# A change to a kernel

A Trainium2 kernel in raw Bass. Each change is traced through the code before it is run; then its result is given, and at the end why.

## The inputs

From the reference program:

~~~python
D_MODEL = 1024
BATCH = 1
SEQ = 256
DEPTH = 2
N_MIXERS = 2
PLE_DIM = 256
FFN_HIDDEN = ((8 * D_MODEL // 3 + 255) // 256) * 256
DA_HEADS = 8
DA_HEAD_DIM = D_MODEL // (2 * DA_HEADS)
Q_BLOCK = 128
NA_HEADS = 16
NA_HEAD_DIM = D_MODEL // NA_HEADS
GRID_W = 64
NA_KR = 8
NA_KC = 16
NORM_EPS = 1e-6
SUBLN_EPS = 1e-5
DEPTH_2 = 1
N_META = 16
D_MIX = D_MODEL
HEAD_DIM = 64
D_ATTN = D_MIX // 2
N_ATTN_HEADS = D_ATTN // HEAD_DIM
D_CONV = D_MIX - D_ATTN
N_CONV_GROUPS = D_CONV // HEAD_DIM
CONV_WIDTH = 3
D_FF = 4 * D_MODEL
EPS = 1e-5
NEG_INF = -1e30
D_IN_PROJ = 3 * D_ATTN + N_ATTN_HEADS + 3 * D_CONV
_drawn_inputs = setup_inputs
def setup_inputs(seed=0):
    out = dict(first_inputs(seed))
    for name, value in second_inputs(seed + 1).items():
        if name != "x":
            out[name + "_2"] = value
    return out
def setup_inputs(seed=0):
    import zlib
    import numpy as np
    out = dict(_drawn_inputs(seed))
    spreads = {}
    factors = {'norm_ple': 4.416,
     'da_lambda_k1': 8.0,
     'da_lambda_q2': 8.0,
     'out_norm_g_2': 3.834,
     'norm_mlp_g_2': 3.586,
     'final_norm_g_2': 2.697}
    for name, (base, spread) in spreads.items():
        noise = np.random.default_rng([zlib.crc32(name.encode()), seed]).standard_normal(out[name].shape)
        drawn = base * np.exp(spread * noise) if base else spread * noise
        out[name] = __import__('jax').numpy.asarray(drawn.astype(out[name].dtype))
    for name, factor in factors.items():
        out[name] = (out[name] * factor).astype(out[name].dtype)
    return out
~~~

## The kernel

This version passes the check below. Parts that the changes do not touch are left out, as marked.

~~~python
import math
from contextlib import ExitStack
import concourse.bass as bass
from concourse import mybir
ALU = mybir.AluOpType
ACT = mybir.ActivationFunctionType
F32 = mybir.dt.float32
F32R = mybir.dt.float32r
I32 = mybir.dt.int32
AX_X = mybir.AxisListType.X
P = 128
D = 1024
S = 256
TB = S // P
META = 16
T = META + S
# ... lines 17 to 30 left out
MASKED = -1e30
# ... lines 32 to 46 left out
def two_blocks_kernel(nc, t, out):
    ctx = ExitStack()
    with ctx:
        def sb(name, shape, dt=F32):
# ... lines 51 to 166 left out
        bank = [ctx.enter_context(nc.psum_tensor(f"bank{i}", [P, 512], F32)) for i in range(8)]
# ... lines 168 to 235 left out
        for n in NORMS:
# ... lines 237 to 239 left out
            elif n != "mix2":
# ... lines 241 to 246 left out
        ATT = [(l, i) for l in range(3) for i in range(8 if l == 1 else 16)]
# ... lines 248 to 271 left out
        scored = Order(sem("scored"), ATT)
        shifted = Order(sem("shifted"), ATT)
# ... lines 274 to 372 left out
            eng.wait_ge(s_used, u + 1)
        def wait(eng, order, *key):
            eng.wait_ge(order.sem, order.nth(*key))
        def split_count(u):
            return 4 * (u + 1) if u < PIECED else u + 1 + 3 * PIECED
        def hl_2(k):
            at = KD * XP * (k // 2 % 2) + KD * XP // 2 * (k // 4) + 2 * S * (k % 2)
            return x_hl[:, at:at + 2 * S]
        def turned_2(v, b, c):
            half = x_hl[:, :].rearrange("p (a r) -> p a r", a=2)[:, :, KD * XP // 2 * c:KD * XP // 2 * c + 4 * S]
            return half.rearrange("p a (k v s) -> p a k v s", k=2, v=2)[:, :, :, v, b * P:(b + 1) * P]
        def first_bank(c, k):
            return bank[((6, 7, 2, 3), (4, 5, 6, 7))[c][k]][:, 0:S]
        def turn_bank(name, b, c):
            if name == "att0" and c == 0:
                return bank[2 * b]
            return bank[6 + b]
        def up_bank(j, b):
            return bank[2 * b] if j == 0 else bank[4 + b]
        def wide_bank(m):
            return bank[(6, 7, 4, 5)[m]][:, :]
        def pp_bank(b, n):
            return bank[4 + n] if b == 0 else bank[2 * n]
# ... lines 396 to 403 stand in the diff
            part, c = part_of_slot(slot)
            return first[part, l, c] + (LEAD[slot] if l == 0 and slot < len(LEAD) else 4)
        def part_bank(part, c):
            return bank[(PARTS.index((part, c)) + 1) % 4]
        GROUP = (4, 4, 8)
        o_hold = hn[:, 1, :].rearrange("p (n c) -> p n c", n=2)
        def value_bank(n):
            return bank[4] if n == 3 else bank[7]
        STEPS_2 = [[], [0], [1, 2]] + [[s] for s in range(3, 19)] + [[]] * 8
        PROB_2 = (0, 256, 640, 896)
        def prob_2(s, n):
            flat = prob[:, :, :].rearrange("p a b -> p (a b)")
            return flat[:, PROB_2[s % 4]:PROB_2[s % 4] + n]
        def unit_of_slot(slot):
            return first["in", "v"] + 1 if slot < 3 else first["in", "c"] + (slot - 3) // 4
        def head_rows(half):
            return slice(64 * half, 64 * half + 64)
        def cu_bank(m):
            return bank[(m + 3) % 4]
        block = ctx.enter_context(nc.Block())
        @block.sync
        def _(sp):
# ... lines 426 to 457 left out
        def _(pool):
# ... lines 459 to 471 left out
            nc.gpsimd.affine_select(out=ident[:, :], in_=ident[:, :], compare_op=ALU.not_equal, fill=1.0, base=0,
# ... lines 473 to 481 left out
            for par in range(2):
                for y in range(2):
# ... lines 484 to 486 left out
                    link(nc.gpsimd.affine_select(out=low, in_=low, compare_op=ALU.is_ge, fill=MASKED,
                                                 base=(35, 3, 3, -29)[n], pattern=[[4, low.shape[1]]], channel_multiplier=-1))
                    high = part[:, 16:32] if n == 0 else part
                    link(nc.gpsimd.affine_select(out=high, in_=high, compare_op=ALU.is_ge, fill=MASKED,
# ... lines 491 to 494 left out
            wait(pool, shifted, 0, 0)
# ... lines 496 to 511 left out
            wait(pool, shifted, 0, 15)
# ... lines 513 to 546 left out
            link(nc.gpsimd.affine_select(out=qx[64:72, 0:8:2, :], in_=qx[64:72, 0:8:2, :], compare_op=ALU.not_equal,
                                         fill=-1.0, base=0, pattern=[[-2, 4], [0, S]], channel_multiplier=1))
            link(nc.gpsimd.affine_select(out=qx[0:8, 1:8:2, :], in_=qx[0:8, 1:8:2, :], compare_op=ALU.not_equal,
                                         fill=-1.0, base=-1, pattern=[[-2, 4], [0, S]], channel_multiplier=1))
# ... lines 551 to 555 left out
            for b in range(2):
                link(nc.gpsimd.affine_select(out=causal[:, b, :], in_=causal[:, b, :], compare_op=ALU.is_ge,
                                             fill=MASKED, base=P * b + META, pattern=[[-1, T]],
# ... lines 559 to 586 left out
        def _(act):
# ... lines 588 to 673 left out
            def exponentials(l, s):
# ... lines 675 to 677 left out
                wait(act, shifted, l, s)
# ... lines 679 to 691 left out
                        ins = nc.scalar.activation(flat[:, T:T + META], flat[:, S:T], ACT.Copy)
                    ins.then_inc(exped.sem, 1)
            def copy_turned(l, i):
                if not 0 <= i < 16:
                    return
                wait(act, p_turned, l, i)
                if i >= 2:
                    wait(act, valued, l, i - 2)
                n = 256 if l == 0 else P * (i % 2 + 2)
                nc.scalar.activation(pt[:, i % 2, 0:n], bank[6][:, 0:n], ACT.Copy).then_inc(p_copied.sem, 1)
            def near_exponentials(p):
                wait(act, shifted, 1, p)
                for m in range(2):
                    for y in range(2):
                        at = 2 * m + y
                        tile = prob[:, p % 3, P * at:P * at + P]
                        ins = nc.scalar.activation(tile, tile, ACT.Exp, scale=-1.0,
                                                   bias=row_neg[:, 2 * (p % 2) + y, m:m + 1],
                                                   accum_out=row_sum[:, y, 2 * p + m:2 * p + m + 1])
                ins.then_inc(exped.sem, 1)
            def near_copy(p):
                wait(act, p_turned, 1, p)
# ... lines 714 to 730 stand in the diff
                    copy_turned(l, s - 2)
                    exponentials(l, s)
                e = s - 3
                if l == 0 and 0 <= e < 16 and e % 4 == 3:
                    values_out(e // 4)
                    value_squares(e // 4)
            def hold_values(n):
                wait(act, valued, 1, 2 * n + 1)
                nc.scalar.activation(o_hold[:, n, :], bank[7][:, :], ACT.Copy).then_inc(o_held.sem, 1)
            def heads_hi(n):
                if n < 2:
                    used(act, first["v", 1, 3])
                    wait(act, o_held, 1, n)
                else:
                    wait(act, valued, 1, 2 * n + 1)
                src = o_hold[:, n, :] if n < 2 else value_bank(n)[:, :]
                nc.scalar.activation(xh[:, 2 * n:2 * n + 2, X0:XP].rearrange("p g (r c) -> p g r c", r=ROWS),
                                     src.rearrange("p (g c r) -> p g r c", g=2, r=ROWS), ACT.Copy).then_inc(turned_hi.sem, 1)
            def values_out(g):
                wait(act, valued, 0, 4 * g + 3)
                nc.scalar.activation(hn[:, :, 256 * g:256 * g + 256],
                                     bank[7][:, :].rearrange("p (b n) -> p b n", b=TB), ACT.Copy).then_inc(o_out0.sem, 1)
# ... lines 753 to 763 left out
                                                   ACT.Square, accum_out=hst_m[:, 8 * (g // 2) + col:8 * (g // 2) + col + 1])
                if blocks[-1] == 1:
                    ins.then_inc(head_sq.sem, 1)
            def last_values(b):
                wait(act, valued, 0, 14 + b)
                nc.scalar.activation(hn[:, b, 768:1024], bank[7 - 3 * b][:, 256 * b:256 * b + 256],
                                     ACT.Copy).then_inc(o_out0.sem, 1)
                value_squares(3, (b,))
            def tail_0():
                for b in range(TB):
                    turn_hi("att0", b, 0)
                copy_turned(0, 12)
                values_out(2)
                exponentials(0, 14)
                copy_turned(0, 13)
                exponentials(0, 15)
                value_squares(2, (0,))
                copy_turned(0, 14)
                copy_turned(0, 15)
                value_squares(2, (1,))
                last_values(0)
                last_values(1)
                split_to(first["wo", 0] + 4)
# ... lines 787 to 795 stand in the diff
            def feed_forward(l):
                n_it, kt, dn = ffn_shape[l]
                name = f"ffn{l}"
                for j in range(n_it):
                    u = first["up", l, j]
                    if j == 0:
                        squares_and_turns(f"wo{l}", name, 0)
                        squares_and_turns(f"wo{l}", name, 1)
                    split_to(u + 2 + 3)
                    if l == 2:
                        for i in range(2):
                            if i == 0:
                                act.wait_ge(s_up2, 3 * j + 2)
                            else:
                                used(act, u + 1)
                            if j >= 1:
                                wait(act, act_a, 2, j - 1, i)
                                for m in range(2):
                                    ins = nc.scalar.activation(e_s[:, i, S * m:S * m + S], wide_bank(2 * i + m)[:, S:2 * S],
                                                               ACT.Copy)
                            else:
                                ins = nc.scalar.activation(e_s[:, i, :], bank[4 + i][:, :], ACT.Relu)
                            ins.then_inc(act_e.sem, 1)
# ... lines 819 to 843 left out
            for l in range(LAYERS):
# ... lines 845 to 857 left out
                        ins = nc.scalar.activation(dst, dst, ACT.Copy, scale=hst[:, at:at + 1])
                    ins.then_inc(heads0.sem, 1)
                def v_copy(c):
                    used(act, first["v", 0, c])
                    cols = slice(256 * c, 256 * c + 256)
                    for b in range(TB):
                        ins = nc.scalar.activation(v_s[:, b, cols], part_bank("v", c)[:, S * b:S * b + S], ACT.Copy,
                                                   scale=rstd[:, b:b + 1])
                    ins.then_inc(v_ready.sem, 1)
                u = first["q", l, 0]
                if l == 1:
                    split_to(u + 2 + 3)
                    spread_root("mix1", bank[4])
                q_out(0)
                def emb_to_hi():
                    wait(act, emb_turned, l)
                    nc.scalar.activation(ah[:, 512:1024], bank[6][:, :], ACT.Copy).then_inc(emb_hi.sem, 1)
                if l == 1:
                    split_to(first["k", l, 0] + 4)
                    emb_to_hi()
                for slot, steps in enumerate(STEPS):
                    part, c = part_of_slot(slot)
                    split_to(split_end(l, slot))
# ... lines 881 to 887 stand in the diff
                        act.wait_ge(s_meta, 32)
                        nc.scalar.activation(meta_junk, meta_s, ACT.Square, scale=D ** -0.5,
                                             accum_out=stat[0:META, 40:41]).then_inc(sumsq.sem, 1)
                    if l == 0 and slot == META_SLOT:
                        wait(act, turned, "meta", 0, 0)
                        nc.scalar.activation(xh[:, :, X0 - META:X0], bank[6][:, 0:P].rearrange("p (k s) -> p k s", k=KD),
                                             ACT.Copy).then_inc(turned_hi.sem, 1)
                    if slot % 2 == 1 and part == "q":
                        q_out(c)
                    if slot % 2 == 1 and part == "v" and l == 0:
                        v_copy(c)
                    if slot == 15 and l == 0:
                        for b in range(TB):
                            head_norms(0, b)
                if l == 0:
                    tail_0()
                else:
                    tail_1()
                if l == 1:
                    split_to(first["wo", l] + 1 + 4)
                else:
                    head_norms(1, 0)
                if l == 0:
# ... lines 911 to 998 left out
            for slot, steps in enumerate(STEPS_2):
# ... lines 1000 to 1002 left out
                for s in steps:
# ... lines 1004 to 1039 left out
        def _(pe):
# ... lines 1041 to 1066 left out
            def tokens_unit(u, kh, banks, name, first_kh, last_kh, cols=(tok(0), tok(1)), signal=None, fine=False):
                w_hi, w_lo = (w.rearrange("p (k n) -> p k n", k=4) for w in unit(u))
                for b, c in enumerate(cols):
# ... lines 1070 to 1088 left out
                    elif kh == last_kh and signal:
                        ins.then_inc(signal, 1)
                    yield
            def features_unit(u, kh, dst, shared, cols, name, fine=False, free=None, signal=None):
# ... lines 1093 to 1095 left out
                for m in range(4):
# ... lines 1097 to 1106 left out
                    elif signal and kh == 1:
# ... lines 1108 to 1110 left out
            def first_unit(steps, name, spots):
                for at, _ in enumerate(steps):
# ... lines 1113 to 1134 left out
            def run(steps):
                for _ in steps:
# ... lines 1137 to 1143 left out
            def score(l, s):
                if s < 16:
                    g, b = s // 2, s % 2
                    if l < 2:
                        if s >= 2 and b == 0:
                            wait(pe, shifted, l, s - 1)
# ... lines 1150 to 1156 left out
                    else:
# ... lines 1158 to 1161 left out
                        if s >= 2:
                            wait(pe, shifted, 2, s - 2)
# ... lines 1164 to 1166 left out
                    ins.then_inc(scored.sem, 1)
            def apply(l, s):
# ... lines 1169 to 1186 left out
                i = s - 3
                if 0 <= i < 16:
                    g, b = i // 2, i % 2
                    wait(pe, p_copied, l, i)
                    if i % 4 == 0 and l == 0:
                        wait(pe, v_ready, l, i // 4)
                    if i == 0 and l == 2:
                        wait(pe, v_ready, 2, 2)
                    if (l, i) == (0, 13):
                        wait(pe, shifted, 0, 15)
                    elif i % GROUP[l] == 0 and i:
                        wait(pe, o_out0 if l == 0 else o_out, l, i // GROUP[l] - 1)
                    if l == 0:
                        src = bank[4] if i in (13, 15) else bank[7]
                        dst = src[:, 256 * b + P * (g % 2):256 * b + P * (g % 2) + P]
                        for kb in range(2):
                            ins = nc.tensor.matmul(dst, pt[:, b, P * kb:P * kb + P], v_s[:, kb, P * g:P * g + P],
                                                   start=(kb == 0), stop=(kb == 1))
                    else:
                        dst = bank[7][:, 256 * b + 64 * (g % 4):256 * b + 64 * (g % 4) + 64]
                        for c in range(b + 2):
                            ins = nc.tensor.matmul(dst, pt[:, b, P * c:P * c + P], vx[:, c, 64 * g:64 * g + 64],
# ... lines 1209 to 1217 stand in the diff
                    for par in range(2):
                        for m in range(2):
                            half, n = slice(64 * m, 64 * m + 64), 2 * y + par
                            at = S * (p % 2) + P * y
                            ins = nc.tensor.matmul(bank[4 + m][BLOCK * par:BLOCK * par + BLOCK, at:at + P],
                                                   q_t[half, p, BLOCK * n:BLOCK * n + BLOCK],
                                                   k_t[half, p, KEY_FROM[n]:KEY_FROM[n] + P], start=True, stop=True)
                ins.then_inc(scored.sem, 1)
            def near_turn(p):
                wait(pe, mixed, 1, p)
                if p >= 1:
                    wait(pe, p_copied, 1, p - 1)
                for at in range(4):
                    cols = slice(P * at, P * at + P)
                    ins = nc.tensor.transpose(bank[6][:, cols], prob[:, p % 3, cols], ident[:, :])
                ins.then_inc(p_turned.sem, 1)
            def near_values(p):
                wait(pe, p_copied, 1, p)
                if p % 2 == 0:
                    wait(pe, v_ready, 1, p // 2)
                    pe.wait_ge(s_between[p // 2], 16 * 4)
                if p in (2, 4):
                    wait(pe, o_held, 1, p // 2 - 1)
                elif p == 6:
                    wait(pe, shifted, 1, 7)
                for n in range(NB):
                    values = (v_s[:, 0, :], v_between[:, 0, :], v_between[:, 1, :], v_s[:, 1, :])[n]
                    for m in range(2):
                        at = 256 * m + BLOCK * n
                        ins = nc.tensor.matmul(value_bank(p // 2)[64 * m:64 * m + 64, S * (p % 2) + BLOCK * n:
                                                                  S * (p % 2) + BLOCK * n + BLOCK],
# ... lines 1249 to 1268 stand in the diff
                apply(l, s)
            def feed_forward_2(up_2):
                n_it, kt, dn = ffn_shape[2]
                first_unit(up_2(0, 0), "ffn2", (1, 2))
                run(up_2(0, 1))
                for b in range(TB):
                    for c in range(2):
                        wait(pe, added, "wo2", c, b)
                for j in range(1, n_it + 1):
                    if j < n_it:
                        run(up_2(j, 0))
                        run(up_2(j, 1))
                    if j < n_it:
                        for d in range(dn):
                            down_part(j, d, 0, False)
                            down_part(j, d, 1, False)
                for b in range(TB):
                    for d in range(dn):
                        down_part(n_it, d, b, d == dn - 1)
            def down_part(j, d, b, last):
                w_hi, w_lo = (w.rearrange("p (k n) -> p k n", k=2) for w in unit(first["down", 2, j - 1] + d))
                wait(pe, a_lo, 2, j - 1, d)
# ... lines 1291 to 1294 left out
                for at, (dst, n, begins) in enumerate(parts):
# ... lines 1296 to 1301 left out
                    elif last:
                        ins.then_inc(summed.sem, 1)
            def feed_forward(l):
# ... lines 1305 to 1319 left out
                def wide_unit(j, kh):
                    w_hi, w_lo = (w.rearrange("p (k n) -> p k n", k=4) for w in unit(first["up", 2, j] + kh))
                    for m in range(4):
# ... lines 1323 to 1334 left out
                        elif kh == 1:
# ... lines 1336 to 1347 left out
                for j in range(1, n_it + 1):
# ... lines 1349 to 1357 left out
                    for d in range(dn):
# ... lines 1359 to 1363 left out
                        for at, (b, k, n) in enumerate(parts):
# ... lines 1365 to 1372 left out
                            elif last and k == 1:
# ... lines 1374 to 1376 left out
                            elif j < n_it and d == dn - 1 and at == 7:
# ... lines 1378 to 1386 left out
            for _ in range(WARM[0]):
                nc.tensor.transpose(bank[0][:, 0:P], ident[:, :], ident[:, :])
            for l in range(LAYERS):
                mix = f"mix{l}"
                if l == 0:
# ... lines 1392 to 1394 left out
                    for _ in range(WARM[1]):
# ... lines 1396 to 1438 left out
                    for b in range(TB):
                        ins = nc.tensor.matmul(bank[4][:, S + b:S + b + 1], r_cols[:, META + P * b:META + P * b + P],
                                               ident[:, 0:1], start=True, stop=True)
                    ins.then_inc(s_rgrid, 1)
                def emb_turn():
                    pe.wait_ge(s_emb, 16 * (l + 1))
                    for b in range(TB):
                        for k in range(2):
                            ins = nc.tensor.transpose(bank[6][:, S * k + b * P:S * k + (b + 1) * P],
                                                      p_s[:, b, k * P:(k + 1) * P], ident[:, :])
                    ins.then_inc(emb_turned.sem, 1)
                if l == 1:
                    emb_turn()
                def head_turns(c):
                    for b in range(TB):
                        wait(pe, *((heads1, 1, 1) if (c, b) == (1, 1) else (heads0, c, b)))
                        turn("att0", b, c)
                def quarters():
                    for part, c in PARTS[2:]:
                        yield from quarter(part, c)
                for slot, _ in enumerate(quarters()):
                    if slot == (EMB_SLOT + 1 if l == 0 else 2):
# ... lines 1461 to 1467 stand in the diff
                        emb_turn()
                    if l == 0 and slot == META_SLOT:
                        wait(pe, p_copied, 0, 9)
                        meta_turn()
                    if slot == 17 and l == 0:
                        head_turns(0)
                def wo_units(kh):
                    both = [tokens_unit(first["wo", l] + 2 * kh + n, kh, (bank[n], bank[2 + n]), f"att{l}", 0, 1,
                                        signal=summed.sem, fine=True) for n in range(2)]
                    for b in range(TB):
                        for steps in both:
# ... lines 1479 to 1492 stand in the diff
                run(tokens_unit(first["wo", l] + 2, 1, (bank[0], bank[2]), f"att{l}", 0, 1, signal=summed.sem))
                last = tokens_unit(first["wo", l] + 3, 1, (bank[1], bank[3]), f"att{l}", 0, 1, signal=summed.sem)
                next(last)
                norm_turns(f"ffn{l}", 0)
                run(last)
                feed_forward(l)
                name = f"ple{l}"
                w_hi, w_lo = (w.rearrange("p (k n) -> p k n", k=2) for w in unit(first["pp", l]))
                for b in range(TB):
                    if b == 1:
                        norm_turns(name, 0)
                    for n in range(2):
                        for k in range(2):
                            cols = slice(512 + S * k + b * P, 512 + S * k + (b + 1) * P)
                            ins = three(pp_bank(b, n)[:, :], (ah[:, cols], al[:, cols]),
                                        (w_hi[:, k, 512 * n:512 * n + 512], w_lo[:, k, 512 * n:512 * n + 512]),
                                        k == 0, k == 1)
                    ins.then_inc(pp_done.sem if b == 0 else s_used, 1)
                norm_turns(name, 1)
                for n in range(2):
                    if n == 1:
                        wait(pe, pp_ready, l, 0)
                    for kh in range(2):
                        steps = tokens_unit(first["gate", l] + 2 * n + kh, kh,
                                            (bank[1], bank[3]) if n == 0 else (bank[4], bank[5]),
                                            name, 0, 1, signal=summed.sem)
                        if n == 1 and kh == 1:
                            next(steps)
                            norm_turns(f"mix{l + 1}", 0)
                        run(steps)
# ... lines 1523 to 1562 left out
            for slot, _ in enumerate(mix_units()):
# ... lines 1564 to 1572 left out
            for at, _ in enumerate(tokens_unit(first["wo", 2], 0, (bank[0], bank[2]), "att2", 0, 1, fine=True)):
# ... lines 1574 to 1583 left out
            for at, _ in enumerate(tokens_unit(first["wo", 2] + 1, 0, (bank[1], bank[3]), "att2", 0, 1, fine=True)):
# ... lines 1585 to 1596 left out
            next(last)
# ... lines 1598 to 1601 left out
        def _(dve):
# ... lines 1603 to 1667 left out
            def turn_lo(name, b, c):
# ... lines 1669 to 1680 left out
                elif name == "att0":
# ... lines 1682 to 1730 left out
                                               in1=stat[:, at + 1:at + 2], op0=ALU.add, op1=ALU.add).then_inc(s_lastsum, 1)
                dve.wait_ge(s_lastsum, 1)
                wait(dve, sumsq, "fin2", 1, 2)
                y, m, t_ = root_y[:, 0:1], root_m[:, 0:1], root_t[:, 0:1]
                nc.vector.tensor_scalar(m, stat[:, 44:45], last_sum[:, 0:1], -0.5, ALU.add, ALU.mult)
                dve.wait_ge(s_lastsq, 2)
                link(nc.vector.reciprocal(y, last_root[:, :]))
                link(nc.vector.scalar_tensor_tensor(out=t_, in0=y, scalar=m, in1=y, op0=ALU.mult, op1=ALU.mult))
                nc.vector.scalar_tensor_tensor(out=rstd[:, 19:20], in0=t_, scalar=1.5, in1=y, op0=ALU.add,
                                               op1=ALU.mult).then_inc(s_froot, 1)
                dve.wait_ge(s_froot, 2)
                wait(dve, added, "dn2", 3, 1)
                for at in (512, 768):
                    cols = slice(at, at + 256)
                    nc.vector.scalar_tensor_tensor(out=hn[:, 1, cols], in0=h[:, 1, cols], scalar=rstd[:, 19:20],
                                                   in1=gains[:, NORMS.index("fin2") % 2, cols], op0=ALU.mult,
                                                   op1=ALU.mult).then_inc(s_final[1], 1)
            def done_half(stage, units_of):
                def done(n, b):
                    if b == 0:
                        wait(dve, summed, stage, n)
                    else:
                        used(dve, units_of[n])
                return done
            def near_shift(p):
                wait(dve, scored, 1, p)
                if p >= 3:
                    wait(dve, p_turned, 1, p - 3)
                for m in range(2):
                    for y in range(2):
                        at = 2 * m + y
                        ins = nc.vector.tensor_tensor_reduce(
                            out=prob[:, p % 3, P * at:P * at + P], in0=bank[4 + m][:, S * (p % 2) + P * y:S * (p % 2) + P * y + P],
# ... lines 1764 to 1769 stand in the diff
                link(nc.vector.reciprocal(r_, row_sum[:, :, 2 * p:2 * p + 2]))
                tiles = prob[:, p % 3, :].rearrange("p (m y s) -> p m y s", m=2, y=2)
# ... lines 1772 to 1780 stand in the diff
                else:
                    shift(l, s)
                if l == 0 and 0 <= s - 1 < 16:
                    mix(s - 1)
                e = s - 3
                if l > 1 and 0 <= e < 16 and e % GROUP[l] == GROUP[l] - 1:
                    values_out(l, e // GROUP[l])
            def shift(l, s):
                if s < 16:
                    g, b = s // 2, s % 2
                    wait(dve, scored, l, s + 1 if l < 2 and b == 0 else s)
                    if s >= (3 if l < 2 else 4):
                        wait(dve, p_turned, l, s - (3 if l < 2 else 4))
                    if l < 2:
                        for m in range(2):
                            ins = nc.vector.tensor_tensor_reduce(
                                out=prob[:, s % 3, 256 * m:256 * m + 256], in0=bank[4 + m][:, S * b:S * b + S],
                                in1=near[:, g, P - P * b:P - P * b + 256], scale=-1.0, scalar=3.0e38,
                                op0=ALU.add, op1=ALU.min, accum_out=row_neg[:, s % 3, m:m + 1])
                        ins.then_inc(shifted.sem, 1)
                    else:
                        n = META + P * (b + 1)
                        nc.vector.tensor_tensor_reduce(
                            out=prob_2(s, n), in0=bank[4 + s % 2][:, 0:n], in1=causal[:, b, 0:n], scale=-1.0,
                            scalar=3.0e38, op0=ALU.add, op1=ALU.min,
                            accum_out=row_neg[:, s % 4, 0:1]).then_inc(shifted.sem, 1)
# ... lines 1807 to 1817 left out
                wait(dve, turned_hi, "att1", n % 2, n // 2)
                src = o_hold[:, n, :] if n < 2 else value_bank(n)[:, :]
                hi, lo = (x[:, 2 * n:2 * n + 2, X0:XP].rearrange("p g (r c) -> p g r c", r=ROWS) for x in (xh, xl))
                nc.vector.tensor_tensor(lo, src.rearrange("p (g c r) -> p g r c", g=2, r=ROWS), hi.bitcast(F32),
                                        ALU.subtract).then_inc(turned_lo.sem, 1)
            def values_out(l, g):
                wait(dve, valued, l, GROUP[l] * (g + 1) - 1)
                r_ = row_inv[:, :, 4 * g:4 * g + 4]
                link(nc.vector.reciprocal(r_, row_sum[:, :, 4 * g:4 * g + 4]))
                for b in range(TB):
                    ins = nc.vector.tensor_tensor(
                        hn[:, b, 256 * g:256 * g + 256].rearrange("p (h d) -> p h d", h=4),
                        bank[7][:, 256 * b:256 * b + 256].rearrange("p (h d) -> p h d", h=4),
                        r_[:, b, :].unsqueeze(2).to_broadcast([P, 4, 64]), ALU.mult)
                ins.then_inc(o_out.sem, 1)
            def tail_0():
                turn_lo("att0", 0, 0)
                mix(13)
                shift(0, 14)
                shift(0, 15)
                mix(14)
                mix(15)
                turn_lo("att0", 1, 0)
# ... lines 1841 to 1847 stand in the diff
                split_to(first["wo", 1] + 4)
            def head_roots(c):
                wait(dve, head_sq, 0, 2 * c + 1)
                g2 = (1.0 - LAM_INIT) ** 2
                m = hst_m[:, 8 * c:8 * c + 8]
                link(nc.vector.tensor_scalar(m, m, 1.0 / (P * g2), EPS_HEAD / g2, ALU.mult, ALU.add))
                inv_root(hst[:, 8 * c:8 * c + 8], m, head_root.sem)
            def head_norms(b):
                wait(dve, head_root, 1)
                for m in range(4):
                    dst = hn[:, b, 512 + P * m:512 + P * (m + 1)]
                    ins = nc.vector.tensor_scalar(dst, dst, hst[:, 8 + 4 * b + m:9 + 4 * b + m], None, ALU.mult)
                ins.then_inc(heads1.sem, 1)
            def head_sums(g):
                wait(dve, head_sq, 2, g)
                for b in range(TB):
                    at = 8 * b + 4 * g
                    ins = nc.vector.tensor_reduce(hst_m[:, at:at + 4],
                                                  head_s[:, b, 256 * g:256 * g + 256].rearrange("p (h d) -> p h d", h=4),
                                                  AX_X, ALU.add)
                link(ins)
            def attention_heads():
                link(nc.vector.tensor_scalar(hst_m[:, :], hst_m[:, :], 1.0 / 64, EPS_2, ALU.mult, ALU.add))
# ... lines 1871 to 1992 left out
            for l in range(LAYERS):
# ... lines 1994 to 2032 left out
                    q_over_rms(0)
                    k_out(0)
                else:
                    split_to(u + 2 + 3)
                    q_over_rms(0)
                    dve.wait_ge(s_rgrid, 1)
                    nc.vector.tensor_copy(r_grid[:, :], bank[4][:, S:S + 2])
                    k_out(0)
                    split_to(first["k", l, 0] + 4)
                def emb_to_lo():
                    wait(dve, emb_hi, l)
                    nc.vector.tensor_tensor(al[:, 512:1024], bank[6][:, :], ah[:, 512:1024].bitcast(F32),
                                            ALU.subtract).then_inc(emb_lo.sem, 1)
                def lambda_value():
                    lambda_sums()
                    dve.wait_ge(s_lamr, 2)
                    nc.vector.tensor_scalar(lam[:, 0:1], lam[:, 2:3], lam[:, 3:4], LAM_INIT, ALU.subtract,
                                            ALU.add).then_inc(s_lamr, 1)
                    dve.wait_ge(s_lamr, 3)
                if l == 0:
                    dve.wait_ge(s_slopes, 1)
                else:
                    emb_to_lo()
# ... lines 2056 to 2062 stand in the diff
                    split_to(split_end(l, slot))
                    if l == 0 and slot == 0:
                        lambda_value()
                    if slot % 2 == 1:
                        {"q": q_over_rms, "k": k_out, "v": v_out}[part](c)
                    if l == 0 and slot == EMB_SLOT:
                        emb_to_lo()
                    if l == 0 and slot == META_SLOT - 3:
                        meta_norm()
                    if l == 0 and slot == META_SLOT:
                        wait(dve, turned_hi, "meta", 0, 0)
                        nc.vector.tensor_tensor(xl[:, :, X0 - META:X0], bank[6][:, 0:P].rearrange("p (k s) -> p k s", k=KD),
                                                xh[:, :, X0 - META:X0].bitcast(F32), ALU.subtract).then_inc(turned_lo.sem, 1)
                if l == 0:
                    tail_0()
                else:
                    tail_1()
                if l == 1:
                    split_to(first["wo", l] + 1 + 4)
                if l == 0:
                    head_roots(1)
                    head_norms(1)
                    split_to(first["wo", 0] + 4)
# ... lines 2086 to 2194 left out
            for slot, steps in enumerate(STEPS_2):
                if slot == 14:
                    head_sums(0)
                for s in steps:
# ... lines 2199 to 2204 left out
                elif slot < 19:
# ... lines 2206 to 2258 left out
~~~

## The check

Each version is built for the chip and then run in the instruction-level simulator with its race detector on. The run must end, and the outputs must be finite and agree with the reference within bounds. A version can fail by a data race, a semaphore race, a deadlock, NaN or inf, wrong values, a read of memory that it has not written, or a refusal by the build. The simulator fills memory that was never written with NaN and refuses most reads of bytes that still belong to an earlier tile.

## Change 1, to the kernel above

~~~diff
--- before.py
+++ after.py
@@ -396,8 +396,11 @@
         SLOTS = 12
         STEPS = [[]] + [[s] for s in range(8)] + [[], [8], [9], [10], [11], [], [], [12], [13]]
         TAIL = 14
-        FILLS = ({14: 1, 15: 3, 16: 1, 17: 1}, {14: 5, 16: 3})
-        KEPT = (3, 4)
+        FILLS = {14: 1, 15: 3, 16: 1, 17: 1}
+        KEPT = 3
+        NEAR_SCORES = {1: 0, 5: 1, 10: 2, 16: 3}
+        NEAR_TURNS = {3: 0, 4: 1, 7: 2, 8: 3, 12: 4, 13: 5}
+        NEAR_VALUES = {5: 0, 10: 1}
         def part_of_slot(slot):
             return PARTS[2 + slot // 2]
         def split_end(l, slot):
@@ -714,17 +717,16 @@
                 if p >= 2:
                     wait(act, valued, 1, p - 2)
                 nc.scalar.activation(pt[:, p % 2, :], bank[6][:, :], ACT.Copy).then_inc(p_copied.sem, 1)
-            def near_step(s):
-                if s % 2 == 0:
-                    near_exponentials(s // 2)
-                    if s >= 2:
-                        near_copy(s // 2 - 1)
-                elif s in (5, 9):
-                    hold_values((s - 5) // 4)
+            def near_slot(slot):
+                if slot in NEAR_TURNS:
+                    near_copy(NEAR_TURNS[slot])
+                if slot in NEAR_VALUES:
+                    hold_values(NEAR_VALUES[slot])
+                if slot in NEAR_SCORES and slot < 16:
+                    for p in range(2):
+                        near_exponentials(2 * NEAR_SCORES[slot] + p)
             def attention_step(l, s):
-                if l == 1:
-                    near_step(s)
-                elif l == 0:
+                if l == 0:
                     exponentials(l, s)
                     copy_turned(l, s - 2)
                 else:
@@ -787,9 +789,10 @@
             def tail_1():
                 heads_hi(0)
                 heads_hi(1)
+                near_exponentials(6)
+                heads_hi(2)
+                near_exponentials(7)
                 near_copy(6)
-                near_exponentials(7)
-                heads_hi(2)
                 near_copy(7)
                 heads_hi(3)
                 split_to(first["wo", 1] + 4)
@@ -881,7 +884,9 @@
                     if l == 0 and slot == 0:
                         act.wait_ge(s_lamr, 1)
                         nc.scalar.activation(lam[:, 2:4], lam[:, 0:2], ACT.Exp).then_inc(s_lamr, 1)
-                    for s in steps:
+                    if l == 1:
+                        near_slot(slot)
+                    for s in steps if l == 0 else ():
                         attention_step(l, s)
                     if l == 0 and slot == EMB_SLOT:
                         emb_to_hi()
@@ -1209,9 +1214,9 @@
                                                    start=(c == 0), stop=(c == b + 1))
                     ins.then_inc(valued.sem, 1)
             def near_score(p):
-                if p >= 1:
-                    wait(pe, shifted, 1, p - 1)
                 if p % 2 == 0:
+                    if p >= 2:
+                        wait(pe, shifted, 1, p - 1)
                     wait(pe, q_ready, 1, p // 2 if p >= 4 else 0)
                     wait(pe, k_ready, 1, p // 2)
                 for y in range(2):
@@ -1249,20 +1254,26 @@
                                                values[:, P * p + 64 * m:P * p + 64 * m + 64], pt[:, p % 2, at:at + BLOCK],
                                                start=True, stop=True)
                 ins.then_inc(valued.sem, 1)
-            def near_step(s):
-                p = s // 2
-                if s % 2 == 0:
-                    if p < 8:
-                        near_score(p)
-                    if 1 <= p < 9:
-                        near_turn(p - 1)
-                    if s == 14:
-                        near_values(5)
-                elif s >= 3 and s != 13:
-                    near_values(p - 1)
+            def near_slot(slot):
+                for p in range(2):
+                    if slot in NEAR_SCORES:
+                        near_score(2 * NEAR_SCORES[slot] + p)
+                for p in range(2):
+                    if slot in NEAR_VALUES:
+                        near_values(2 * NEAR_VALUES[slot] + p)
+                if slot in NEAR_TURNS:
+                    near_turn(NEAR_TURNS[slot])
+            def near_tail(fill):
+                near_values(4)
+                near_values(5)
+                fill(5)
+                near_turn(6)
+                fill(2)
+                near_turn(7)
+                fill(4)
+                near_values(6)
+                near_values(7)
             def attention_step(l, s):
-                if l == 1:
-                    return near_step(s)
                 if s % 2 == 0:
                     score(l, s)
                     score(l, s + 1)
@@ -1461,7 +1472,9 @@
                         wait(pe, emb_lo, l)
                     if l == 0 and slot == META_SLOT + 2:
                         need("meta", 0, 0)
-                    for s in STEPS[slot]:
+                    if l == 1:
+                        near_slot(slot)
+                    for s in STEPS[slot] if l == 0 else ():
                         attention_step(l, s)
                     if l == 0 and slot == EMB_SLOT:
                         wait(pe, p_copied, 0, 5)
@@ -1479,14 +1492,17 @@
                             for _ in range(4):
                                 yield next(steps)
                 wo_first = wo_units(0)
-                left = 16 - KEPT[l]
-                for s in range(TAIL, 19 - l):
+                left = [16 - KEPT]
+                def fill(n):
+                    for _ in range(n):
+                        next(wo_first)
+                    left[0] -= n
+                if l == 1:
+                    near_tail(fill)
+                for s in range(TAIL, 19) if l == 0 else ():
                     attention_step(l, s)
-                    for _ in range(FILLS[l].get(s, 0)):
-                        next(wo_first)
-                        left -= 1
-                for _ in range(left):
-                    next(wo_first)
+                    fill(FILLS.get(s, 0))
+                fill(left[0])
                 if l == 0:
                     head_turns(1)
                 run(wo_first)
@@ -1764,6 +1780,12 @@
                             in1=biases[:, 2 * p + m, 1 - y, :], scale=-1.0, scalar=3.0e38, op0=ALU.add, op1=ALU.min,
                             accum_out=row_neg[:, 2 * (p % 2) + y, m:m + 1])
                 ins.then_inc(shifted.sem, 1)
+            def near_slot(slot):
+                if slot + 1 in NEAR_TURNS:
+                    near_norm(NEAR_TURNS[slot + 1])
+                if slot in NEAR_SCORES:
+                    near_shift(2 * NEAR_SCORES[slot])
+                    near_shift(2 * NEAR_SCORES[slot] + 1)
             def near_norm(p):
                 wait(dve, exped, 1, p)
                 r_ = row_inv[:, :, 2 * p:2 * p + 2]
@@ -1772,9 +1794,7 @@
                 nc.vector.tensor_tensor(tiles, tiles, r_.rearrange("p y m -> p m y").unsqueeze(3).to_broadcast([P, 2, 2, P]),
                                         ALU.mult).then_inc(mixed.sem, 1)
             def attention_step(l, s):
-                if l == 1:
-                    (near_shift if s % 2 == 0 else near_norm)(s // 2)
-                elif l == 0:
+                if l == 0:
                     if s % 2 == 0:
                         shift(l, s)
                         shift(l, s + 1)
@@ -1841,7 +1861,7 @@
             def tail_1():
                 heads_lo(0)
                 heads_lo(1)
-                near_shift(7)
+                near_norm(6)
                 heads_lo(2)
                 near_norm(7)
                 heads_lo(3)
@@ -2056,7 +2076,9 @@
                     dve.wait_ge(s_near, 16)
                 for slot, steps in enumerate(STEPS):
                     part, c = part_of_slot(slot)
-                    for s in steps:
+                    if l == 1:
+                        near_slot(slot)
+                    for s in steps if l == 0 else ():
                         attention_step(l, s)
                     if slot == 14 and l == 0:
                         head_roots(0)
~~~

### Trace

1. Hunks in order.
 - Constants: `FILLS` and `KEPT` become layer-0 values. New tables are `NEAR_SCORES = {1:0,5:1,10:2,16:3}`, `NEAR_TURNS` and `NEAR_VALUES`.
 - ScalarE `near_slot`: replaces `near_step`; touches bank 6, bank 7, `pt`, `prob`, and the semaphores exped, p_copied and o_held.
 - ScalarE `tail_1`: `near_exponentials(6)` moves here, with a new order.
 - ScalarE loop: layer 1 goes through `near_slot`.
 - PE `near_score`: the wait on `shifted` survives only for even p >= 2 (banks 4 and 5).
 - PE `near_slot` and `near_tail`: scores, values and turns are regrouped by slot.
 - PE loops: `near_slot` per slot, and `fill` in the tail.
 - VectorE `near_slot`: norms one slot ahead of turns, shifts in pairs; `near_shift` itself has no edited line.
 - VectorE `tail_1`: `near_norm(6)` replaces `near_shift(7)`.
 - VectorE loop: layer 1 goes through `near_slot`.

2. Slot tables. `STEPS` has 1 + 8 + 9 = 18 slots. In the old code score(0), (2), (4) and (6) stood at slots 1, 5, 10 and 16. The new pairs (0,1), (2,3), (4,5), (6,7) stand at the same slots, so `k_ready` p//2 and `q_ready` are asked for no earlier than before. Values 0 move from slot 4 to slot 5 and values 2 from slot 8 to slot 10, both later, so `v_ready` and `s_between` are no harder to meet.

3. Softmax statistics. Does shift(2) overwrite `row_neg[2*(p%2)+y]` before exp(0) has read it? VectorE runs norm(0) at slot 2, which does `wait(dve, exped, 1, p)`, and norm(1) at slot 3; shifts 2 and 3 follow at slot 5. Middle: norms 2 and 3 (slots 6, 7) precede shifts 4 and 5 (slot 10). Last: norms 4 and 5 (slots 11, 12) precede shifts 6 and 7 (slot 16). Each reuse has its exped wait in front.

4. `prob[:, p % 3]`. Shift(3) writes slot 0 after `wait(dve, p_turned, 1, p - 3)`, that is turn 0 at PE slot 3. Shifts 4 and 5 wait for turns 1 and 2, and shifts 6 and 7 for turns 3 and 4. All those turns stand in earlier PE slots (4, 7, 8, 12), so no cycle arises.

5. `pt` and bank 6. Copy(p) waits for valued(p-2); turn(p) waits for p_copied(p-1). Copy 2 at slot 7 needs valued 0 from slot 5. Copies 4 and 5 at slots 12 and 13 need valued 2 and 3 from slot 10. Both orders hold.

6. Bank 7. Values 0 and 1 at slot 5 are followed by `hold_values(0)`, which waits for valued 1. Values 2 waits for o_held 0, and values 4 in the tail for o_held 1. ScalarE's read and the next PE write are separated.

7. Tail, for deadlock.
 - PE: values 4, values 5, fill 5, turn 6, fill 2, turn 7, fill 4, values 6, values 7.
 - ScalarE: hi 0, hi 1, exp 6, hi 2, exp 7, copy 6, copy 7, hi 3.
 - VectorE: lo 0, lo 1, norm 6, lo 2, norm 7, lo 3.
 
 Turn 6 needs mixed 6, which needs exped 6, which needs shift 6 of slot 16. Hi 2 needs valued 5, issued before any fill. Turn 7 needs mixed 7 (exped 7, after hi 2) and p_copied 6 (turn 6). Values 6 and 7 need those copies, and hi 3 needs valued 7. No cycle is visible. The fills total 5 + 2 + 4 = 11 of 13, and `fill(left[0])` takes the last 2. The wo operand waits inside `tokens_unit` are left out.

8. The removed wait. Old: `if p >= 1: wait(pe, shifted, 1, p - 1)` for every p. New: only under `p % 2 == 0` with p >= 2. Score(1) therefore starts right behind score(0), with no wait on VectorE. Its matmuls write `bank[4 + m][BLOCK * par:..., at:at + P]`, with at = 256 * (p % 2) + 128 * y. For p=0 the columns are 0-255 of banks 4 and 5, and for p=1 columns 256-511 of the same two banks. Columns are disjoint, but the bank is shared.

9. What does the reader wait for? `near_shift(p)` begins `wait(dve, scored, 1, p)`. For p=0 that passes once score(0) increments `scored`; score(1) need not be done. It then reads `bank[4 + m][:, S * (p % 2) + P * y:...]` on all 128 partitions in banks 4 and 5, while PE writes score(1) there. The two values of par cover both partition blocks, so both engines touch common quadrants.

10. Is something else ordering them? Score(1) has no other wait: the q and k waits are also under the even branch. `near_shift(0)` has no turn wait (p < 3), and VectorE's `near_slot(1)` does no norm, since slot 2 is not in `NEAR_TURNS`. Any `split_to` in front of it concerns split weights of a unit; its body is left out, and its call follows the steps on VectorE. Nothing printed makes shift(0) wait for score(1). By contrast layer 0's `shift` waits for `s + 1 if l < 2 and b == 0`, precisely the second of its pair, and its `score` drops the odd wait in the same way. Only half of that scheme has been carried over here.

11. Consequence. The Trainium skill's PSUM page states that a TensorE write and a VectorE read in the same bank and quadrant at one time collide even at disjoint columns, and that the guard must be by bank, not by address. PE issues score(1) immediately after score(0), just when VectorE is released, so overlap is likely. The same gap recurs at p=2/3, 4/5 and 6/7.

12. Other direction: shift(1) waits for scored 1, and score(2) waits for shifted(1), so across pairs the banks are guarded. Values 6 into bank 4 waits for shifted 7. Only the inside of a pair is open.

13. Weighing: the buffer reuse and the tail's wait graph hold on the printed lines. The fault met first is at layer 1, slot 1: the write of score(1) and the read of shift(0) in banks 4 and 5 are unordered. The columns being disjoint, the values may well stay right in simulation, but the bank conflict should be reported first. The forecast is a data race.

Verdict before the run: it fails with a data race (chance of passing: 5 in 100).

### Result

The version failed with a data race.

~~~text
PsumBankConflict: PSUM bank conflict (core 0): DVE READ(bank4) and the earlier PE WRITE(bank4) both use PSUM bank 4, partitions 0-31, and nothing orders them: the earlier instruction is PE instruction #2051 and engine DVE is only synchronized with PE instructions through #2046.
Prior Instruction I-4641 :  PE Matmult out=[dt.float32@bank4_set+384:[[512, 64], [1, 128]]] in=[dt.float32@kb_reg_set+352:[[8320, 64], [1, 128]], dt.float32@q_reg_set+384:[[2048, 64], [1, 64]]] start_tensor_calc=True stop_tensor_calc=True tile_size=(64, 64) tile_position=(0, 0) 
Current Instruction I-9476 : DVE TENSOR_TENSOR_REDUCE_ADD_MIN wait:S[scored]>=17 out=[dt.float32@prob_set:[[1536, 128], [1, 128]], dt.float32@row_neg_set:[[8, 128], [1, 1]]] in=[dt.float32@bank4_set:[[512, 128], [1, 128]], dt.float32@kb_reg_set+2304:[[8320, 128], [1, 128]], 300000000000000000000000000000000000000, -1] isa_opcode=174 verify=True op_name=TENSOR_TENSOR_REDUCE_ADD_MIN rd1_en=True subdim=0 shape=CustomDveShape.TTSS imm2=0.0 row=2 perf_max=0 stateful=False 
~~~

## Trying a fix

Steps 8 to 11 found it. The message's DVE read of bank4 waits only for `S[scored]>=17`, score 0 of layer 1; PE's write at +384 is score 1's. `near_shift` must wait for its pair's second score, covering all four pairs and both banks.

~~~diff
--- before.py
+++ after.py
@@ -1770,5 +1770,5 @@
                 return done
             def near_shift(p):
-                wait(dve, scored, 1, p)
+                wait(dve, scored, 1, p + 1 - p % 2)
                 if p >= 3:
                     wait(dve, p_turned, 1, p - 3)
~~~

Shifts 0, 2, 4 and 6 now wait for scores 1, 3, 5 and 7; odd shifts keep their wait. Each odd score directly follows its even partner on PE with no wait, so no cycle arises. The next pair already waits for the odd shift, which guards the banks the other way. A second fault in the regrouped tail or left-out operand waits is the remaining risk, but the printed graph holds. Chance of passing: 86 in 100.

The patched version passed the check.

The run confirms that waiting for the pair's second score removes the reported conflict and that the regrouped tail ends with right values; the patched version was not run on a chip. The patch cures the fault. It gives up the overlap of an even shift with its pair's odd score. Restoring the PE's wait on `shifted` for odd p would also order the two, but takes back that part of the change.

## Why change 1 failed

Engines must be kept apart in PSUM by bank and quadrant, not by address; the rule stands in the message and in the Trainium skill's PSUM page. Before the change, `wait(pe, shifted, 1, p - 1)` stood in front of every score from p = 1, so the PE did not write while the earlier shift read.

By that page a chip would be harmed whenever the accesses overlap in time: `PSUM_COLLISION`, with colliding reads mostly returning wrong data, disjoint columns included.

The trace in hindsight. The forecast was right. Steps 8 to 10 decided it, with layer 0's `s + 1 if l < 2 and b == 0` as the missing half.

Step 7 left the wo operand waits open and step 10 the body of `split_to`. The message settles that `split_to` gives no order here, and the pass of the patched version settles that the tail does not deadlock. The recurrence at p = 2/3, 4/5 and 6/7 in step 11 follows from the code but was not run separately; `p + 1 - p % 2` closes those too.

To carry over. When a change lets the PE issue two producers back to back into one PSUM bank, check that the second write and the read of the first result are ordered wherever they share a quadrant, even where the columns are disjoint. Either the reader waits for the second producer, or the second producer waits for the reader.
